# A change to a kernel

A Trainium2 kernel in raw Bass. Each change is traced through the code before it is run; then its result is given, and at the end why.

## The inputs

From the reference program:

~~~python
D_MODEL = 2048
BATCH = 1
SEQ = 256
DEPTH = 1
EPS = 1e-6
CHUNK = 128
A_GROUPS = 8
A_WIDTH = 1024
A_GROUP_DIM = A_WIDTH // A_GROUPS
B_WIDTH = 1024
SHORT_CONV = 3
ATTN_HEADS = 8
ATTN_HEAD_DIM = 128
C_WIDTH = ATTN_HEADS * ATTN_HEAD_DIM
IDX_HEADS = 16
IDX_HEAD_DIM = 64
TOPK_MAX = 256
Q_BLOCK = 128
NUM_BUCKETS = 32
MAX_DISTANCE = 128
NEG_INF = -1e30
SECTION_SIZES = (
    A_WIDTH, A_WIDTH, A_WIDTH,
    B_WIDTH, B_WIDTH, B_WIDTH, B_WIDTH,
    C_WIDTH, C_WIDTH, C_WIDTH, C_WIDTH,
    IDX_HEADS * IDX_HEAD_DIM, IDX_HEAD_DIM, IDX_HEADS,
    D_MODEL, D_MODEL, D_MODEL,
)
IN_COLS = 18512
kernel_name = "hybrid_gated_sgu_shortconv_dsa"
_drawn_inputs = setup_inputs
def setup_inputs(seed: int = 0) -> dict:
    key = jax.random.key(seed)
    ks = jax.random.split(key, 14)
    f32 = jnp.float32
    nrm = lambda k, shape, s: jax.random.normal(k, shape, f32) * s
    return {
        "x": nrm(ks[0], (BATCH, SEQ, D_MODEL), 1.0),
        "norm_g": 1.0 + nrm(ks[1], (DEPTH, D_MODEL), 0.02),
        "w_in": nrm(ks[2], (DEPTH, D_MODEL, IN_COLS), D_MODEL ** -0.5),
        "a_ws": nrm(ks[3], (DEPTH, A_GROUPS, CHUNK, CHUNK), CHUNK ** -0.5),
        "a_b": 1.0 + nrm(ks[4], (DEPTH, A_GROUPS, CHUNK), 0.1),
        "b_conv": nrm(ks[5], (DEPTH, SHORT_CONV, B_WIDTH), SHORT_CONV ** -0.5),
        "p_a": nrm(ks[6], (DEPTH, A_WIDTH, D_MODEL), A_WIDTH ** -0.5),
        "p_b": nrm(ks[7], (DEPTH, B_WIDTH, D_MODEL), B_WIDTH ** -0.5),
        "p_c": nrm(ks[8], (DEPTH, C_WIDTH, D_MODEL), C_WIDTH ** -0.5),
        "w_o": nrm(ks[9], (DEPTH, D_MODEL, D_MODEL), D_MODEL ** -0.5),
        "rel_bias": nrm(ks[10], (NUM_BUCKETS, ATTN_HEADS), 0.5),
        "final_g": 1.0 + nrm(ks[11], (D_MODEL,), 0.02),
    }
def setup_inputs(seed=0):
    import zlib
    import numpy as np
    out = dict(_drawn_inputs(seed))
    spreads = {}
    factors = {'norm_g': 3.01, 'final_g': 8.444, 'a_b': 5.079, 'rel_bias': 4.338}
    for name, (base, spread) in spreads.items():
        noise = np.random.default_rng([zlib.crc32(name.encode()), seed]).standard_normal(out[name].shape)
        drawn = base * np.exp(spread * noise) if base else spread * noise
        out[name] = __import__('jax').numpy.asarray(drawn.astype(out[name].dtype))
    for name, factor in factors.items():
        out[name] = (out[name] * factor).astype(out[name].dtype)
    return out
~~~

## The kernel

This version passes the check below. Parts that the changes do not touch are left out, as marked.

~~~python
from contextlib import ExitStack
import concourse.bass as bass
from concourse import mybir
F32 = mybir.dt.float32
F32R = mybir.dt.float32r
ACT = mybir.ActivationFunctionType
ALU = mybir.AluOpType
AX_X = mybir.AxisListType.X
P = 128
SEQ = 256
D = 2048
T = SEQ // P
KD = D // P
WIDTH = 1024
KW = WIDTH // P
HEADS = 8
IDX_HEADS = 16
IDX_DIM = 64
TOPK = 64
BUCKETS = 32
MAX_DISTANCE = 128
TAPS = 3
EPS = 1e-6
NEG = -1e30
TAKEN = -3e38
SCALE = float(P) ** -0.5
N = 512
RING = 4
KS = 2
SUB = KD // KS
SUBP = KW // KS
A_U, A_V, A_Z = 0, 1024, 2048
B_G, B_C, B_X, B_Z = 3072, 4096, 5120, 6144
C_Q, C_K, C_V, C_Z = 7168, 8192, 9216, 10240
I_Q, I_K = 11264, 12288
G_A, G_B, G_C = 12368, 14416, 16464
IKW = IDX_DIM + IDX_HEADS
PHASE1 = [(C_Z, 2), (I_Q, 2)]
PHASE2 = [(C_Q, 6), (B_G, 2)]
# ... lines 40 to 52 left out
SUBO = SUBP0 + 4 * 3 * SUBP
SUBS = SUBO + 4 * SUB
CH1, CH2, CH3, CH4, CH5, CH6, CH7, CHP, CHO = 1, 5, 13, 15, 19, 27, 35, 37, 49
Q, K, V, BG, BX, BZ = 0, 2, 4, 6, 8, 10
EARLY = 12
CZ, IQ, BC, AZ, YB, AU, AV, GB, GC, GA = 0, 2, 2, 2, 2, 4, 6, 6, 10, 14
KEEP = 18
def trunk(nc, x, norm_g, w_in, a_ws, a_b, b_conv, p_a, p_b, p_c, w_o, rel_bias, final_g,
          identity, flip, buckets, out):
    table_dram = nc.dram_tensor("bias_table", (HEADS, N), F32).ap()
# ... lines 63 to 67 left out
    with ExitStack() as ctx:
        def sb(name, shape, dt=F32):
            return ctx.enter_context(nc.sbuf_tensor(name, shape, dt))
        def sem(name):
            return ctx.enter_context(nc.semaphore(name))
# ... lines 73 to 75 left out
        hh = sb("hh", [P, KD, SEQ], F32R)
        hl = sb("hl", [P, KD, SEQ], F32R)
        guard = nc.sbuf_tensor("early", [P, T, EARLY * N], F32)
        early = guard.__enter__()
# ... lines 80 to 82 left out
        keep = sb("keep", [P, T, KEEP * N])
        ws_t = sb("ws_t", [P, KW, P])
        ident = sb("ident", [P, P])
# ... lines 86 to 89 left out
        stats = sb("stats", [P, 48])
        psum = ctx.enter_context(nc.psum_tensor("psum", [P, 8, N], F32))
        acc = [psum[:, t] for t in range(T)]
        bank = [psum[:, 2 + i] for i in range(6)]
        acc_p = [[psum[:, T * b + t] for t in range(T)] for b in range(3)]
        bank_m = [psum[:, 6 + i] for i in range(2)]
        def section(buf, slot, n=2):
            return buf[:, :, slot * N:(slot + n) * N]
        def chunk(buf, slot, t):
            return buf[:, t, bass.ds(slot * N, N)]
        def block(buf, slot, i):
            return buf[:, :, bass.ds(slot * N + i * P, P)]
        def blk(ap):
            return ap.rearrange("p (a c) -> p a c", c=P)
        x_s = section(keep, 4, 4)
        squared = section(keep, 0, 4)
        xg = section(keep, 12, 4)
        g_row = early[0:1, 1, 0:D]
        ones = early[0:1, 1, 2048:2048 + P]
        g_all = [psum[:, i] for i in (7, 6, 1, 0)]
        g_s = keep[:, 0, 8 * N:12 * N]
        diag = early[:, 1, 2560:2560 + T * P].rearrange("p (t c) -> p t c", t=T)
        ikw_acc = psum[0:IKW, 7, 0:SEQ]
        ws_s = early[:, 0, 0:KW * P]
        small = early[:, 0, 2048:2048 + P]
        onehot = early[0:BUCKETS, 0, 2560:2560 + N]
        rel = early[0:BUCKETS, 0, 3072:3072 + HEADS]
        table = early[0:HEADS, 0, 3584:3584 + N]
        flip_s = early[:, 0, 4096:4096 + P]
        iw_s = early[IDX_DIM:IKW, 0, 4608:4608 + SEQ]
        bias_rev = keep[:, 1, 8 * N:12 * N]
        bias = keep[:, 0, 8 * N:12 * N].rearrange("p (h s) -> p h s", h=HEADS)
        bias_m = keep[:, 0, 12 * N:18 * N].rearrange("p (h s) -> p h s", h=HEADS)
        score = keep[:, 0, 4 * N:4 * N + 384]
# ... lines 124 to 132 left out
        prob_t = keep[:, 1, 16 * N:16 * N + 384]
        nmax, rowsum, rrow = stats[:, 16:18], stats[:, 18:20], stats[:, 20:22]
        cg_s = early[:, 0, 0:N].rearrange("p (w t c) -> p w t c", w=2, t=T)
        conv_y = early[:, 0, N:N + SEQ]
        wsg = early[:, 0, 2 * N:2 * N + P]
        merged = section(keep, 0, 1)
        part = section(keep, 1, 1)
        x_o = section(keep, 2, 4)
        fg_all = keep[:, 0, 10 * N:14 * N]
        y_out = section(keep, 14, 4)
        ssq = stats[:, 24:32].rearrange("p (t c) -> p t c", t=T)
        var, root, inv, tmp2 = stats[:, 32:34], stats[:, 34:36], stats[:, 36:38], stats[:, 38:40]
        scratch = stats[:, 40:41]
        x_loaded = [sem(f"x_loaded{i}") for i in range(2 * T)]
        g_loaded = sem("g_loaded")
        ident_loaded, small_loaded = sem("ident_loaded"), sem("small_loaded")
        raw_loaded = [sem(f"raw_loaded{s}") for s in range(RING)]
        high_split = sem("high_split")
        low_split = sem("low_split")
        sub_used = sem("sub_used")
        tile0_done = sem("tile0_done")
        evac = [sem(f"evac{t}") for t in range(T)]
        sq_done, var_done, root_done = sem("sq_done"), sem("var_done"), sem("root_done")
        norm_step = sem("norm_step")
        const_ready, g_ready, g_copied, diag_ready = sem("const_ready"), sem("g_ready"), sem("g_copied"), sem("diag_ready")
        xt_done, hh_ready, hl_ready = sem("xt_done"), sem("hh_ready"), sem("hl_ready")
        xg_ready = [sem(f"xg_ready{t}") for t in range(T)]
        iws_ready, iwt_done, iw_ready = sem("iws_ready"), sem("iwt_done"), sem("iw_ready")
        small_done, small_ready, ws_masked = sem("small_done"), sem("small_ready"), sem("ws_masked")
        table_done, table_ready, table_stored = sem("table_done"), sem("table_ready"), sem("table_stored")
        bias_loaded, bias_done, bias_ready = sem("bias_loaded"), sem("bias_done"), sem("bias_ready")
        iq_ready, iqt_done, iqt_ready = sem("iq_ready"), sem("iqt_done"), sem("iqt_ready")
        index_done, relu_ready, score_step = sem("index_done"), sem("relu_ready"), sem("score_step")
        score_masked, top_step, mask_ready, bias_masked = sem("score_masked"), sem("top_step"), sem("mask_ready"), sem("bias_masked")
        silu_ready, gate_step = sem("silu_ready"), sem("gate_step")
        qk_ready, qkt_done, qkt_ready, logit_done = sem("qk_ready"), sem("qkt_done"), sem("qkt_ready"), sem("logit_done")
        soft_step, prob_ready, probt_done, probt_ready = sem("soft_step"), sem("prob_ready"), sem("probt_done"), sem("probt_ready")
        pv_done, yc_step = sem("pv_done"), sem("yc_step")
        cg_ready, cgt_done, conv_step = sem("cg_ready"), sem("cgt_done"), sem("conv_step")
# ... lines 172 to 181 left out
        def _(sp):
            for i in range(2 * T):
                t, half = i // 2, slice((i % 2) * WIDTH, (i % 2 + 1) * WIDTH)
                sp.dma_start(x_s[:, t, half], x_v[:, t, half]).then_inc(x_loaded[i], 16)
            for n in range(2):
                sp.dma_start(raw[:, n, 0:KW * IKW].rearrange("p (k c) -> p k c", k=KW),
                             w_in_v[:, n * KW:(n + 1) * KW, I_K:I_K + IKW]).then_inc(raw_loaded[n], 16)
            def load(n, slot, k0, weights, col):
                sp.wait_ge(low_split, n - RING + 1)
                sp.dma_start(raw[:, slot].rearrange("p (k c) -> p k c", k=KS),
                             weights[:, k0:k0 + KS, bass.ds(col, N)]).then_inc(raw_loaded[slot], 16)
# ... lines 193 to 219 left out
                t, half = i % T, slice((i // T) * WIDTH, (i // T + 1) * WIDTH)
                sp.wait_ge(y_ready[t], i // T + 1)
                sp.dma_start(out_v[:, t, half], y_out[:, t, half]).then_inc(stored, 16)
            sp.wait_ge(stored, 16 * 2 * T)
        @block_.gpsimd
        def _(pool):
            pool.dma_start(rel, rel_bias).then_inc(small_loaded, 16)
            pool.dma_start(small[0:KW], a_b[0]).then_inc(small_loaded, 16)
            pool.dma_start(small[KW:KW + TAPS * KW], b_conv[0].rearrange("r (k c) -> (r k) c", c=P)).then_inc(small_loaded, 16)
            pool.dma_start(onehot, buckets).then_inc(small_loaded, 16)
            pool.dma_start(flip_s, flip).then_inc(small_loaded, 16)
            pool.dma_start(ws_s.rearrange("p (g s) -> p g s", g=KW), a_ws[0].rearrange("g t s -> t g s")).then_inc(small_loaded, 16)
            for i in range(4):
                c = slice(i * N, (i + 1) * N)
                if i % 2 == 0:
                    pool.wait_ge(x_loaded[2 + i // 2], 16)
                pool.wait_ge(g_copied, i + 1)
                pool.tensor_tensor(xg[:, 1, c], x_s[:, 1, c], g_s[:, c], ALU.mult).then_inc(xg_ready[1], 1)
            pool.wait_ge(table_ready, 1)
            pool.dma_start(table_dram, table).then_inc(table_stored, 16)
            pool.wait_ge(table_stored, 16)
            pool.dma_start(bias_rev.rearrange("p (h s) -> p h s", h=HEADS),
                           bass.AP(table_dram.tensor, 0, [[1, P], [N, HEADS], [1, SEQ]])).then_inc(bias_loaded, 16)
            pool.wait_ge(small_ready, 4)
            pool.affine_select(out=ws_t[:], in_=ws_t[:], compare_op=ALU.is_ge, fill=0.0, base=0,
                               pattern=[[0, KW], [1, P]], channel_multiplier=-1).then_inc(ws_masked, 1)
            pool.wait_ge(score_step, 1 + 4 * HEADS)
            for i, c in enumerate((0, SEQ)):
                pool.affine_select(out=score[:, c:c + P], in_=score[:, c:c + P], compare_op=ALU.is_ge, fill=NEG,
                                   base=0, pattern=[[-1, P]], channel_multiplier=1).then_inc(score_masked, 1)
            pool.wait_ge(mask_ready, 1)
            for c in (0, SEQ):
                pool.affine_select(out=mask[:, c:c + P], in_=mask[:, c:c + P], compare_op=ALU.is_ge, fill=NEG,
                                   base=0, pattern=[[-1, P]], channel_multiplier=1).then_inc(bias_masked, 1)
            pool.wait_ge(bias_masked, 2)
            pool.wait_ge(bias_ready, 4)
            for h in range(HEADS):
                pool.tensor_tensor(bias_m[:, h, 0:P], bias[:, h, P:SEQ], mask[:, 0:P], ALU.add).then_inc(bias_masked, 1)
                pool.tensor_tensor(bias_m[:, h, P:], bias[:, h], mask[:, P:], ALU.add).then_inc(bias_masked, 1)
            pool.wait_ge(fg_loaded, 16)
            for j in range(4):
                for t in range(T):
                    c = slice(j * N, (j + 1) * N)
                    pool.wait_ge(xo_ready[t], j + 1)
                    pool.tensor_tensor(y_out[:, t, c], x_o[:, t, c], fg_all[:, c], ALU.mult).then_inc(xf_ready, 1)
        @block_.scalar
        def _(act):
            def split(n, slot, turn, width=KS * N):
                act.wait_ge(raw_loaded[slot], 16 * (turn + 1))
                act.copy(wh[:, slot, 0:width], raw[:, slot, 0:width]).then_inc(high_split, 1)
            def split_ahead(base, it, per, g):
                act.wait_ge(sub_used, base + per * it + g + 1)
                split(0, (SUB1 + g) % RING, (base - SUB1) // RING + (per // RING) * it + (SUB1 + g) // RING + 1)
            def move(q, dst):
                act.wait_ge(tile0_done, q)
                act.copy(dst, acc[0]).then_inc(evac[0], 1)
            act.dma_start(g_row, norm_g).then_inc(g_loaded, 16)
            act.dma_start(ident[:], identity).then_inc(ident_loaded, 16)
            act.wait_ge(const_ready, 2)
            act.activation(scratch, tmp2[:, 0:1], ACT.Sqrt)
            for t in range(T):
                for i in range(2):
                    if t == 0:
                        for c in range(2 * i, 2 * i + 2):
                            act.wait_ge(g_ready, c + 1)
                            act.copy(g_s[:, c * N:(c + 1) * N], g_all[c]).then_inc(g_copied, 1)
                    act.wait_ge(x_loaded[2 * t + i], 16)
                    half = slice(i * WIDTH, (i + 1) * WIDTH)
                    act.activation(squared[:, t, half], x_s[:, t, half], ACT.Square,
                                   accum_out=ssq[:, t, i:i + 1]).then_inc(sq_done, 1)
                act.wait_ge(var_done, 2 * t + 2)
                act.activation(root[:, t:t + 1], var[:, t:t + 1], ACT.Sqrt).then_inc(root_done, 1)
            for i in range(2 * KD // 4):
                t, k = i // 4, 4 * (i % 4)
                if i == 4:
                    for n in range(2):
                        split(n, n, 0, KW * IKW)
                act.wait_ge(xt_done, i + 1)
                act.copy(hh[:, k:k + 4, t * P:(t + 1) * P], blk(bank[i % 4])).then_inc(hh_ready, 1)
            for n in range(2, 4):
                split(n, n, 0)
            act.wait_ge(sub_used, 1)
            split(4, 0, 1)
            act.wait_ge(sub_used, 2)
            act.mul(iw_s, ikw_acc[IDX_DIM:IKW], IDX_HEADS ** -0.5 * IDX_DIM ** -0.5).then_inc(iws_ready, 1)
            act.copy(ik_t[0:IDX_DIM], ikw_acc[0:IDX_DIM]).then_inc(evac[0], 1)
            split(5, 1, 1)
            act.wait_ge(small_done, 3)
            act.copy(ab_t[:], bank[1][:, 0:KW]).then_inc(small_ready, 1)
            act.copy(conv_t[:], bank[1][:, KW:KW + TAPS * KW].rearrange("p (r k) -> p r k", r=TAPS)).then_inc(small_ready, 1)
            for i in range(2):
                act.copy(ws_t[:, 4 * i:4 * i + 4], blk(bank[2 + i])).then_inc(small_ready, 1)
            act.wait_ge(table_done, 1)
            act.copy(table, bank[4][0:HEADS]).then_inc(table_ready, 1)
            act.wait_ge(iwt_done, 1)
            act.copy(iw[:], bank[0][:, 0:T * IDX_HEADS].rearrange("p (t h) -> p t h", t=T)).then_inc(iw_ready, 1)
            with act.Fori(0, 4) as c:
                for g in range(SUB):
# ... lines 318 to 321 left out
            for i in range(4):
                act.copy(keep[:, 0, (8 + i) * N:(9 + i) * N], bank[i]).then_inc(bias_ready, 1)
            with act.Fori(0, 8) as c:
                for g in range(SUB):
                    if g == 0:
                        act.copy(iq_s, block(keep, IQ, c)).then_inc(iq_ready, 1)
                    if g == 2:
                        act.wait_ge(iqt_done, c + 1)
                        act.copy(iq_t, bank[0][:, 0:SEQ]).then_inc(iqt_ready, 1)
                    if g == 4:
                        act.wait_ge(index_done, c + 1)
# ... lines 333 to 337 left out
            for c in range(2):
                for g in range(SUB):
                    if c == 0 and g == 1:
                        act.activation(section(keep, CZ), section(keep, CZ), ACT.Silu).then_inc(silu_ready, 1)
                    if g == SUB - 1:
                        move(CH3 + c, chunk(keep, BC + c, 0))
# ... lines 344 to 350 left out
            act.wait_ge(evac[0], CH5)
            act.activation(section(early, BZ), section(early, BZ), ACT.Silu).then_inc(silu_ready, 1)
            with act.Fori(0, 8) as c:
                for g in range(SUB):
                    if g == 0:
                        for w, slot in enumerate((Q, K)):
                            act.copy(qk_s[:, w], block(early, slot, c)).then_inc(qk_ready, 1)
                    if g == 2:
                        act.wait_ge(qkt_done, c + 1)
                        act.copy(qk_t, bank[0]).then_inc(qkt_ready, 1)
                    if g == 4:
                        act.wait_ge(soft_step, 4 * c + 4)
# ... lines 363 to 369 left out
            act.wait_ge(evac[0], CH6)
            act.activation(section(keep, AZ), section(keep, AZ), ACT.Silu).then_inc(silu_ready, 1)
            with act.Fori(0, 8) as c:
                for g in range(SUB):
                    if g == 0:
                        for w, slot in enumerate((BX, BG)):
                            act.copy(cg_s[:, w], block(early, slot, c)).then_inc(cg_ready, 1)
                    if g == 3:
                        act.copy(wsg, ws_t[:, bass.ds(c, 1)].rearrange("p a t -> p (a t)")).then_inc(wsg_ready, 1)
                    if g == SUB - 1:
                        move(CH6 + c, chunk(keep, GC + c, 0))
                    split_ahead(SUB6, c, SUB, g)
            for c in range(2):
                for g in range(SUB):
                    n = SUB * c + g
                    if n % 2:
                        i = n // 2
                        act.wait_ge(yt_done, i + 1)
                        act.copy(yh[:, 2 * i:2 * i + 2], bank[i % 2].rearrange("p (k t) -> p k t", k=2)).then_inc(yh_ready, 1)
                    if n % 4 == 2:
                        k = n // 2 - 1
# ... lines 391 to 400 left out
            def high_merged(j, i):
                act.wait_ge(mt_done, 2 * j + i + 1)
                act.copy(hh[:, bass.ds(4 * j + 2 * i, 2)], bank_m[i].rearrange("p (k t) -> p k t", k=2)).then_inc(mh_ready, 1)
            def outputs(j, first):
                for n in range(3 * SUBP):
                    if n % SUBP == 0:
                        gate = (GC, GA, GB)[n // SUBP]
                        here = keep[:, :, bass.ds((gate + j) * N, N)]
                        act.activation(here, here, ACT.Sigmoid).then_inc(sig_ready, 1)
                    if n in (2, 3) and not first:
                        high_merged(j - 1, n - 2)
                    split_ahead(SUBP0, j, 3 * SUBP, n)
# ... lines 413 to 415 left out
            def squares(j):
                for t in range(T):
                    act.wait_ge(xo_ready[t], j + 1)
                    act.activation(part[:, t], x_o[:, t, bass.ds(j * N, N)], ACT.Square,
                                   accum_out=ssq[:, t, bass.ds(j, 1)]).then_inc(ssq_ready, 1)
# ... lines 421 to 433 left out
            squares(3)
            act.wait_ge(var_done, 2 * T + 1)
            act.activation(root, var, ACT.Sqrt).then_inc(root_done, 1)
            act.wait_ge(xf_ready, 4 * T)
            act.wait_ge(inv_ready, T + 1)
# ... lines 439 to 442 left out
        def _(dve):
            def split(n, slot, width=KS * N):
                dve.wait_ge(high_split, n + 1)
                dve.tensor_tensor(wl[:, slot, 0:width], raw[:, slot, 0:width], wh[:, slot, 0:width].bitcast(F32),
                                  ALU.subtract).then_inc(low_split, 1)
            def split_ahead(base, it, per, g):
                split(base + per * it + g + RING, (SUB1 + g) % RING)
            def move(q, last, dst):
                dve.wait_ge(sub_used, last + 1)
                dve.tensor_copy(dst, acc[1]).then_inc(evac[1], 1)
            steps, invs = [0], [0]
            def rsqrt(cols):
                v, r, i, s = (a[:, cols] for a in (var, root, inv, tmp2))
                for op in (lambda: dve.reciprocal(i, r),
                           lambda: dve.tensor_tensor(s, i, i, ALU.mult),
                           lambda: dve.tensor_tensor(s, s, v, ALU.mult),
                           lambda: dve.tensor_scalar(s, s, -0.5, 1.5, ALU.mult, ALU.add)):
                    op().then_inc(norm_step, 1)
                    steps[0] += 1
                    dve.wait_ge(norm_step, steps[0])
                invs[0] += 1
                dve.tensor_tensor(i, i, s, ALU.mult).then_inc(inv_ready, 1)
                dve.wait_ge(inv_ready, invs[0])
            dve.memset(tmp2, 1.0).then_inc(const_ready, 1)
            dve.memset(ones, 1.0).then_inc(const_ready, 1)
            def variance(t):
                dve.wait_ge(sq_done, 2 * t + 1)
                dve.tensor_scalar(tmp2[:, t:t + 1], ssq[:, t, 0:1], 1.0 / D, EPS, ALU.mult, ALU.add).then_inc(var_done, 1)
                dve.wait_ge(sq_done, 2 * t + 2)
                dve.wait_ge(var_done, 2 * t + 1)
                dve.scalar_tensor_tensor(var[:, t:t + 1], ssq[:, t, 1:2], 1.0 / D, tmp2[:, t:t + 1],
                                         ALU.mult, ALU.add).then_inc(var_done, 1)
            def diagonal(t):
                dve.wait_ge(root_done, t + 1)
                dve.wait_ge(var_done, 2 * t + 2)
                rsqrt(slice(t, t + 1))
                if t == 0:
                    dve.wait_ge(ident_loaded, 16)
                dve.tensor_scalar(diag[:, t], ident[:], inv[:, t:t + 1], None, ALU.mult).then_inc(diag_ready, 1)
            dve.wait_ge(const_ready, 2)
            for i in range(4):
                c = slice(i * N, (i + 1) * N)
                if i % 2 == 0:
                    dve.wait_ge(x_loaded[i // 2], 16)
                dve.wait_ge(g_copied, i + 1)
                dve.tensor_tensor(xg[:, 0, c], x_s[:, 0, c], g_s[:, c], ALU.mult).then_inc(xg_ready[0], 1)
                if i == 1:
                    variance(0)
                if i == 2:
                    diagonal(0)
            variance(1)
            diagonal(1)
            for i in range(2 * KD // 4):
                t, k = i // 4, 4 * (i % 4)
                if i == 4:
                    for n in range(2):
                        split(n, n, KW * IKW)
                dve.wait_ge(hh_ready, i + 1)
                dve.tensor_tensor(hl[:, k:k + 4, t * P:(t + 1) * P], blk(bank[i % 4]),
                                  hh[:, k:k + 4, t * P:(t + 1) * P].bitcast(F32), ALU.subtract).then_inc(hl_ready, 1)
            for n in range(2, 4):
                split(n, n)
            split(4, 0)
            dve.wait_ge(evac[0], 1)
            dve.tensor_copy(ik_t[IDX_DIM:P], ik_t[0:IDX_DIM]).then_inc(evac[1], 1)
            split(5, 1)
            dve.memset(score, 0.0).then_inc(score_step, 1)
            with dve.Fori(0, 4) as c:
                for g in range(SUB):
                    if g == SUB - 1:
                        move(0, SUB1 + SUB * c + g, chunk(keep, CZ + c, 1))
                    split_ahead(SUB1, c, SUB, g)
            with dve.Fori(0, 8) as c:
                for g in range(SUB):
                    if g == 5:
                        for h in range(2):
                            dve.wait_ge(relu_ready, 2 * c + h + 1)
                            for t, s in enumerate((slice(0, P), slice(P, 384))):
                                if t == 0:
                                    dve.wait_ge(score_step, 4 * c + 2 * h + 1)
                                dve.scalar_tensor_tensor(score[:, s], relu[:, h, s], iw[:, t, bass.ds(2 * c + h, 1)],
                                                         score[:, s], ALU.mult, ALU.add).then_inc(score_step, 1)
                    if g == SUB - 1:
                        move(0, SUB2 + SUB * c + g, chunk(early, c, 1))
# ... lines 527 to 541 left out
            dve.wait_ge(top_step, 2 * 2 * TOPK // 8)
            dve.tensor_scalar(mask, score, 0.5 * TAKEN, NEG, ALU.is_gt, ALU.mult).then_inc(mask_ready, 1)
            with dve.Fori(0, 4) as c:
                for g in range(SUB):
# ... lines 546 to 549 left out
            dve.wait_ge(evac[1], CH5)
            dve.tensor_tensor(section(early, BX), section(early, BX), section(keep, BC), ALU.mult).then_inc(gate_step, 1)
            dve.wait_ge(silu_ready, 2)
            dve.tensor_tensor(section(early, BG), section(early, BG), section(early, BZ), ALU.mult).then_inc(gate_step, 1)
            dve.wait_ge(bias_masked, 2 + 2 * HEADS)
            with dve.Fori(0, 8) as c:
                for g in range(SUB):
                    if g == 3:
                        dve.wait_ge(logit_done, c + 1)
                        dve.scalar_tensor_tensor(logit, bank[1][:, 0:384], SCALE,
                                                 bias_m[:, bass.ds(c, 1)].rearrange("p a s -> p (a s)"),
                                                 ALU.mult, ALU.add).then_inc(soft_step, 1)
                        dve.wait_ge(soft_step, 4 * c + 1)
                        dve.reduce_max(tmp2[:, 0:1], logit[:, 0:P], AX_X).then_inc(soft_step, 1)
                        dve.reduce_max(tmp2[:, 1:2], logit[:, P:], AX_X).then_inc(soft_step, 1)
                        dve.wait_ge(soft_step, 4 * c + 3)
                        dve.tensor_scalar(nmax, tmp2, -1.0, None, ALU.mult).then_inc(soft_step, 1)
                    if g == 5:
                        dve.wait_ge(probt_done, c + 1)
# ... lines 569 to 571 left out
                    if g == 7:
                        dve.wait_ge(pv_done, c + 1)
                        dve.wait_ge(yc_step, 3 * c + 1)
                        for t in range(T):
                            here = keep[:, t, bass.ds(CZ * N + c * P, P)]
                            dve.scalar_tensor_tensor(here, bank[3][:, t * P:(t + 1) * P], rrow[:, t:t + 1], here,
                                                     ALU.mult, ALU.mult).then_inc(yc_step, 1)
                    if g == SUB - 1:
                        move(0, SUB5 + SUB * c + g, chunk(keep, AZ + c, 1))
                    split_ahead(SUB5, c, SUB, g)
            dve.wait_ge(silu_ready, 3)
            dve.tensor_tensor(section(keep, AU), section(keep, AU), section(keep, AZ), ALU.mult).then_inc(gate_step, 1)
            dve.wait_ge(gate_step, 3)
            with dve.Fori(0, 8) as c:
                for g in range(SUB):
                    if g == 2:
                        dve.wait_ge(cgt_done, c + 1)
                        tap = [conv_t[:, r, bass.ds(c, 1)] for r in range(TAPS)]
                        dve.tensor_scalar(conv_y, bank[0][:, 0:SEQ], tap[2], None, ALU.mult).then_inc(conv_step, 1)
                        for r in range(1, TAPS):
                            dve.wait_ge(conv_step, 4 * c + r)
# ... lines 593 to 625 left out
            def low_merged(j, i):
                dve.wait_ge(mh_ready, 2 * j + i + 1)
                here = bass.ds(4 * j + 2 * i, 2)
                dve.tensor_tensor(hl[:, here], bank_m[i].rearrange("p (k t) -> p k t", k=2), hh[:, here].bitcast(F32),
                                  ALU.subtract).then_inc(ml_ready, 1)
            def outputs(j, first):
                for n in range(3 * SUBP):
                    if n in (2, 3) and not first:
                        low_merged(j - 1, n - 2)
                    if n % SUBP == SUBP - 1:
# ... lines 636 to 639 left out
                        dve.wait_ge(tile0_done, CHP + 3 * j + b)
                        dve.tensor_tensor(dst[:, 0], acc_p[b][0], keep[:, 0, bass.ds((gate + j) * N, N)], ALU.mult).then_inc(evac[0], 1)
                        dve.wait_ge(sub_used, SUBP0 + 3 * SUBP * j + n + 1)
                        dve.tensor_tensor(dst[:, 1], acc_p[b][1], keep[:, 1, bass.ds((gate + j) * N, N)], ALU.mult).then_inc(evac[1], 1)
                        for t in range(T if b else 0):
                            dve.wait_ge(evac[t], CHP + 3 * j + b + 1)
# ... lines 646 to 653 left out
            def residual(j, t):
                here = x_o[:, t, bass.ds(j * N, N)]
                dve.tensor_tensor(here, psum[:, bass.ds(T * j + t, 1)].rearrange("p a n -> p (a n)"), here,
                                  ALU.add).then_inc(xo_ready[t], 1)
# ... lines 658 to 679 left out
            dve.wait_ge(ssq_ready, T * 4)
            dve.reduce_sum(tmp2, ssq, AX_X).then_inc(norm_step, 1)
            steps[0] += 1
            dve.wait_ge(norm_step, steps[0])
            dve.tensor_scalar(var, tmp2, 1.0 / D, EPS, ALU.mult, ALU.add).then_inc(var_done, 1)
            dve.wait_ge(root_done, T + 1)
            dve.wait_ge(var_done, 2 * T + 1)
            rsqrt(slice(0, T))
            dve.wait_ge(xf_ready, 4 * T)
            for i in range(2):
                here = y_out[:, 1, i * WIDTH:(i + 1) * WIDTH]
                dve.tensor_scalar(here, here, inv[:, 1:2], None, ALU.mult).then_inc(y_ready[1], 1)
        @block_.tensor
        def _(pe):
            def product(n, slot, g, last, high, low, k0, q, width=N, ks=KS, free=None, dst=acc):
                pe.wait_ge(low_split, n + 1)
                w_h, w_l = (w[:, slot, 0:ks * width].rearrange("p (k c) -> p k c", k=ks) for w in (wh, wl))
                for t in range(T):
# ... lines 698 to 700 left out
                    for j in range(ks):
                        h, l = high[:, k0 + j, tok], low[:, k0 + j, tok]
                        start, stop = g == 0 and j == 0, last and j == ks - 1
                        to = dst[t][:, 0:width]
                        pe.matmul(to, h, w_h[:, j], start=start, stop=False)
                        pe.matmul(to, h, w_l[:, j], start=False, stop=False)
                        mm = pe.matmul(to, l, w_h[:, j], start=False, stop=stop)
                    if last and t == 0:
                        mm.then_inc(tile0_done, 1)
                mm.then_inc(sub_used, 1)
            def transpose(dst, src):
                return pe.transpose(dst, src, ident[:])
            pe.wait_ge(const_ready, 2)
            pe.wait_ge(g_loaded, 16)
            for i in range(4):
                pe.matmul(g_all[i], ones, g_row[:, i * N:(i + 1) * N], start=True, stop=True).then_inc(g_ready, 1)
            for i in range(2 * KD // 4):
                t, k = i // 4, 4 * (i % 4)
                if k == 0:
                    pe.wait_ge(diag_ready, t + 1)
                pe.wait_ge(xg_ready[t], i % 4 + 1)
                if t == 1:
                    pe.wait_ge(hl_ready, i - 3)
                for j in range(4):
                    mm = pe.matmul(bank[i % 4][:, j * P:(j + 1) * P], xg[:, t, (k + j) * P:(k + j + 1) * P], diag[:, t],
                                   start=True, stop=True)
                mm.then_inc(xt_done, 1)
            for k in range(KD):
                n, i = k // KW, k % KW
                if i == 0:
                    pe.wait_ge(low_split, n + 1)
                if k % 4 == 0:
                    pe.wait_ge(hl_ready, KD // 4 + k // 4 + 1)
                w_h, w_l = (w[:, n, i * IKW:(i + 1) * IKW] for w in (wh, wl))
                pe.matmul(ikw_acc, w_h, hh[:, k], start=k == 0, stop=False)
                pe.matmul(ikw_acc, w_l, hh[:, k], start=False, stop=False)
                mm = pe.matmul(ikw_acc, w_h, hl[:, k], start=False, stop=k == KD - 1)
                if k == KW - 1:
                    mm.then_inc(sub_used, 1)
            mm.then_inc(sub_used, 1)
            some = KW + TAPS * KW
            pe.wait_ge(small_loaded, 16 * 6)
            pe.transpose(bank[1][:, 0:some], small[0:some], ident[0:some, 0:some]).then_inc(small_done, 1)
            for i in range(2):
                for j in range(4):
                    mm = transpose(bank[2 + i][:, j * P:(j + 1) * P], ws_s[:, (4 * i + j) * P:(4 * i + j + 1) * P])
                mm.then_inc(small_done, 1)
            pe.matmul(bank[4][0:HEADS], rel, onehot, start=True, stop=True).then_inc(table_done, 1)
            pe.wait_ge(iws_ready, 1)
            for t in range(T):
                mm = pe.transpose(bank[0][:, t * IDX_HEADS:(t + 1) * IDX_HEADS], iw_s[:, t * P:(t + 1) * P],
                                  ident[IDX_DIM:IKW, IDX_DIM:IKW])
            mm.then_inc(iwt_done, 1)
            with pe.Fori(0, 4) as c:
                for g in range(SUB):
# ... lines 756 to 758 left out
            for i in range(4):
                mm = pe.matmul(bank[i], flip_s, bias_rev[:, i * N:(i + 1) * N], start=True, stop=True)
            mm.then_inc(bias_done, 1)
            with pe.Fori(0, 8) as c:
                for g in range(SUB):
                    product(SUB2 + SUB * c + g, (SUB1 + g) % RING, g, g == SUB - 1, hh, hl, KS * g, CH2 + c, free=evac)
                    if g == 1:
                        pe.wait_ge(bias_ready, 4)
                        pe.wait_ge(iq_ready, c + 1)
                        for t in range(T):
                            mm = transpose(bank[0][:, t * P:(t + 1) * P], iq_s[:, t])
                        mm.then_inc(iqt_done, 1)
                    if g == 3:
                        pe.wait_ge(iqt_ready, c + 1)
                        for h in range(2):
                            half = slice(h * IDX_DIM, (h + 1) * IDX_DIM)
                            pe.matmul(bank[1 + h][:, 0:P], iq_t[half, 0:P], ik_t[half, 0:P], start=True, stop=True)
                            mm = pe.matmul(bank[1 + h][:, P:384], iq_t[half, P:SEQ], ik_t[half], start=True, stop=True)
                        mm.then_inc(index_done, 1)
            for c in range(2):
                for g in range(SUB):
# ... lines 780 to 783 left out
            with pe.Fori(0, 8) as c:
                for g in range(SUB):
                    product(SUB5 + SUB * c + g, (SUB1 + g) % RING, g, g == SUB - 1, hh, hl, KS * g, CH5 + c, free=evac)
                    if g == 1:
                        pe.wait_ge(qk_ready, 2 * c + 2)
                        for w in range(2):
                            for t in range(T):
                                mm = transpose(bank[0][:, (2 * w + t) * P:(2 * w + t + 1) * P], qk_s[:, w, t])
                        mm.then_inc(qkt_done, 1)
                    if g == 2:
                        pe.wait_ge(qkt_ready, c + 1)
                        pe.matmul(bank[1][:, 0:P], qk_t[:, 0:P], qk_t[:, SEQ:SEQ + P], start=True, stop=True)
                        pe.matmul(bank[1][:, P:384], qk_t[:, P:SEQ], qk_t[:, SEQ:], start=True,
                                  stop=True).then_inc(logit_done, 1)
                    if g == 4:
                        pe.wait_ge(prob_ready, 2 * c + 2)
                        for i in range(3):
                            mm = transpose(bank[2][:, i * P:(i + 1) * P], prob[:, i * P:(i + 1) * P])
                        mm.then_inc(probt_done, 1)
                    if g == 6:
                        pe.wait_ge(probt_ready, c + 1)
# ... lines 805 to 807 left out
                        pe.matmul(bank[3][:, P:SEQ], prob_t[:, SEQ:384], v[1], start=False,
                                  stop=True).then_inc(pv_done, 1)
            with pe.Fori(0, 8) as c:
                for g in range(SUB):
# ... lines 812 to 836 left out
            def transpose_merged(j):
                pe.wait_ge(merge_ready, T * j + T)
                for i in range(2):
                    for k in range(2):
                        for t in range(T):
                            mm = transpose(bank_m[i][:, (2 * k + t) * P:(2 * k + t + 1) * P],
                                           merged[:, t, (2 * i + k) * P:(2 * i + k + 1) * P])
                    mm.then_inc(mt_done, 1)
            def outputs(j, first):
                for n in range(3 * SUBP):
                    b, g = n // SUBP, n % SUBP
                    free = evac if b == 0 or not first else None
                    product(SUBP0 + 3 * SUBP * j + n, (SUB1 + n) % RING, g, g == SUBP - 1, yh, yl,
                            b * KW + KS * g, CHP + 3 * j + b - (0 if first else 2), free=free, dst=acc_p[b])
                    if n == 1 and not first:
                        transpose_merged(j - 1)
# ... lines 853 to 856 left out
            def acc_o(j):
                return [psum[:, bass.ds(T * j + t, 1)].rearrange("p a n -> p (a n)") for t in range(T)]
# ... lines 859 to 868 left out
def yl_after(i):
    n = 2 * i + 1
    return (n + 1) // 2 + (n + 2) // 4
_INS = ['x', 'norm_g', 'w_in', 'a_ws', 'a_b', 'b_conv', 'p_a', 'p_b', 'p_c', 'w_o', 'rel_bias', 'final_g']
def _constants():
    import numpy as np
    eye = np.eye(P, dtype=np.float32)
    dist = np.maximum(SEQ - 1 - np.arange(N), 0)
    exact = BUCKETS // 2
    large = exact + (np.log(np.maximum(dist, 1) / exact) / np.log(MAX_DISTANCE / exact) * (BUCKETS - exact)).astype(np.int64)
    bucket = np.where(dist < exact, dist, np.minimum(large, BUCKETS - 1))
    onehot = (np.arange(BUCKETS)[:, None] == bucket[None]).astype(np.float32)
    return {"identity": eye, "flip": np.ascontiguousarray(eye[::-1]), "buckets": onehot}
def kernel(**inputs):
    import numpy as np
    import concourse.bacc as bacc
    from concourse.bass_utils import run_bass_kernel_spmd
    nc = bacc.Bacc("TRN2", target_bir_lowering=False, num_devices=1)
    arrays = {name: np.ascontiguousarray(inputs[name]) for name in _INS}
    arrays.update(_constants())
    args = [nc.dram_tensor(name, a.shape, F32, kind="ExternalInput").ap() for name, a in arrays.items()]
    out = nc.dram_tensor("out", (1, SEQ, D), F32, kind="ExternalOutput").ap()
    trunk(nc, *args, out)
    r = run_bass_kernel_spmd(nc, [arrays], core_ids=[0])
    return r.results[0]["out"]
~~~

## The check

Each version is built for the chip and then run in the instruction-level simulator with its race detector on. The run must end, and the outputs must be finite and agree with the reference within bounds. A version can fail by a data race, a semaphore race, a deadlock, NaN or inf, wrong values, a read of memory that it has not written, or a refusal by the build. The simulator fills memory that was never written with NaN and refuses most reads of bytes that still belong to an earlier tile.

## Change 1, to the kernel above

~~~diff
--- before.py
+++ after.py
@@ -24,6 +24,7 @@
 NEG = -1e30
 TAKEN = -3e38
 SCALE = float(P) ** -0.5
+WARM_UP = 16
 N = 512
 RING = 4
 KS = 2
@@ -103,12 +104,11 @@
             return ap.rearrange("p (a c) -> p a c", c=P)
         x_s = section(keep, 4, 4)
         squared = section(keep, 0, 4)
-        xg = section(keep, 12, 4)
-        g_row = early[0:1, 1, 0:D]
-        ones = early[0:1, 1, 2048:2048 + P]
-        g_all = [psum[:, i] for i in (7, 6, 1, 0)]
-        g_s = keep[:, 0, 8 * N:12 * N]
-        diag = early[:, 1, 2560:2560 + T * P].rearrange("p (t c) -> p t c", t=T)
+        diag = early[:, 1, 0:T * P].rearrange("p (t c) -> p t c", t=T)
+        g_s = early[0:KD, 1, N:N + P]
+        g_t = early[:, 1, 2 * N:2 * N + KD]
+        one = early[:, 1, 3 * N:3 * N + 1]
+        scratch = early[:, 1, 3 * N + 1:3 * N + 2]
         ikw_acc = psum[0:IKW, 7, 0:SEQ]
         ws_s = early[:, 0, 0:KW * P]
         small = early[:, 0, 2048:2048 + P]
@@ -142,7 +142,6 @@
         y_out = section(keep, 14, 4)
         ssq = stats[:, 24:32].rearrange("p (t c) -> p t c", t=T)
         var, root, inv, tmp2 = stats[:, 32:34], stats[:, 34:36], stats[:, 36:38], stats[:, 38:40]
-        scratch = stats[:, 40:41]
         x_loaded = [sem(f"x_loaded{i}") for i in range(2 * T)]
         g_loaded = sem("g_loaded")
         ident_loaded, small_loaded = sem("ident_loaded"), sem("small_loaded")
@@ -154,9 +153,8 @@
         evac = [sem(f"evac{t}") for t in range(T)]
         sq_done, var_done, root_done = sem("sq_done"), sem("var_done"), sem("root_done")
         norm_step = sem("norm_step")
-        const_ready, g_ready, g_copied, diag_ready = sem("const_ready"), sem("g_ready"), sem("g_copied"), sem("diag_ready")
+        const_ready, gt_done, gt_ready, diag_ready = sem("const_ready"), sem("gt_done"), sem("gt_ready"), sem("diag_ready")
         xt_done, hh_ready, hl_ready = sem("xt_done"), sem("hh_ready"), sem("hl_ready")
-        xg_ready = [sem(f"xg_ready{t}") for t in range(T)]
         iws_ready, iwt_done, iw_ready = sem("iws_ready"), sem("iwt_done"), sem("iw_ready")
         small_done, small_ready, ws_masked = sem("small_done"), sem("small_ready"), sem("ws_masked")
         table_done, table_ready, table_stored = sem("table_done"), sem("table_ready"), sem("table_stored")
@@ -229,12 +227,6 @@
             pool.dma_start(onehot, buckets).then_inc(small_loaded, 16)
             pool.dma_start(flip_s, flip).then_inc(small_loaded, 16)
             pool.dma_start(ws_s.rearrange("p (g s) -> p g s", g=KW), a_ws[0].rearrange("g t s -> t g s")).then_inc(small_loaded, 16)
-            for i in range(4):
-                c = slice(i * N, (i + 1) * N)
-                if i % 2 == 0:
-                    pool.wait_ge(x_loaded[2 + i // 2], 16)
-                pool.wait_ge(g_copied, i + 1)
-                pool.tensor_tensor(xg[:, 1, c], x_s[:, 1, c], g_s[:, c], ALU.mult).then_inc(xg_ready[1], 1)
             pool.wait_ge(table_ready, 1)
             pool.dma_start(table_dram, table).then_inc(table_stored, 16)
             pool.wait_ge(table_stored, 16)
@@ -273,29 +265,36 @@
             def move(q, dst):
                 act.wait_ge(tile0_done, q)
                 act.copy(dst, acc[0]).then_inc(evac[0], 1)
-            act.dma_start(g_row, norm_g).then_inc(g_loaded, 16)
             act.dma_start(ident[:], identity).then_inc(ident_loaded, 16)
-            act.wait_ge(const_ready, 2)
-            act.activation(scratch, tmp2[:, 0:1], ACT.Sqrt)
+            act.dma_start(g_s, norm_g.rearrange("o (k c) -> (o k) c", c=P)).then_inc(g_loaded, 16)
+            act.wait_ge(const_ready, 1)
+            act.activation(scratch, one, ACT.Sqrt)
+            def root_of(t):
+                act.wait_ge(var_done, 2 * t + 2)
+                act.activation(root[:, t:t + 1], var[:, t:t + 1], ACT.Sqrt).then_inc(root_done, 1)
             for t in range(T):
                 for i in range(2):
-                    if t == 0:
-                        for c in range(2 * i, 2 * i + 2):
-                            act.wait_ge(g_ready, c + 1)
-                            act.copy(g_s[:, c * N:(c + 1) * N], g_all[c]).then_inc(g_copied, 1)
                     act.wait_ge(x_loaded[2 * t + i], 16)
                     half = slice(i * WIDTH, (i + 1) * WIDTH)
                     act.activation(squared[:, t, half], x_s[:, t, half], ACT.Square,
                                    accum_out=ssq[:, t, i:i + 1]).then_inc(sq_done, 1)
-                act.wait_ge(var_done, 2 * t + 2)
-                act.activation(root[:, t:t + 1], var[:, t:t + 1], ACT.Sqrt).then_inc(root_done, 1)
+                if t == 0:
+                    root_of(0)
+                    act.wait_ge(gt_done, 1)
+                    act.copy(g_t, bank[5][:, 0:KD]).then_inc(gt_ready, 1)
+            act.wait_ge(gt_ready, 1)
             for i in range(2 * KD // 4):
                 t, k = i // 4, 4 * (i % 4)
+                if i == 1:
+                    root_of(1)
                 if i == 4:
                     for n in range(2):
                         split(n, n, 0, KW * IKW)
                 act.wait_ge(xt_done, i + 1)
-                act.copy(hh[:, k:k + 4, t * P:(t + 1) * P], blk(bank[i % 4])).then_inc(hh_ready, 1)
+                for j in range(4):
+                    last = act.activation(hh[:, k + j, t * P:(t + 1) * P], bank[i % 4][:, j * P:(j + 1) * P], ACT.Copy,
+                                        scale=g_t[:, k + j:k + j + 1])
+                last.then_inc(hh_ready, 1)
             for n in range(2, 4):
                 split(n, n, 0)
             act.wait_ge(sub_used, 1)
@@ -463,8 +462,7 @@
                 invs[0] += 1
                 dve.tensor_tensor(i, i, s, ALU.mult).then_inc(inv_ready, 1)
                 dve.wait_ge(inv_ready, invs[0])
-            dve.memset(tmp2, 1.0).then_inc(const_ready, 1)
-            dve.memset(ones, 1.0).then_inc(const_ready, 1)
+            dve.memset(one, 1.0).then_inc(const_ready, 1)
             def variance(t):
                 dve.wait_ge(sq_done, 2 * t + 1)
                 dve.tensor_scalar(tmp2[:, t:t + 1], ssq[:, t, 0:1], 1.0 / D, EPS, ALU.mult, ALU.add).then_inc(var_done, 1)
@@ -479,27 +477,23 @@
                 if t == 0:
                     dve.wait_ge(ident_loaded, 16)
                 dve.tensor_scalar(diag[:, t], ident[:], inv[:, t:t + 1], None, ALU.mult).then_inc(diag_ready, 1)
-            dve.wait_ge(const_ready, 2)
-            for i in range(4):
-                c = slice(i * N, (i + 1) * N)
-                if i % 2 == 0:
-                    dve.wait_ge(x_loaded[i // 2], 16)
-                dve.wait_ge(g_copied, i + 1)
-                dve.tensor_tensor(xg[:, 0, c], x_s[:, 0, c], g_s[:, c], ALU.mult).then_inc(xg_ready[0], 1)
-                if i == 1:
-                    variance(0)
-                if i == 2:
-                    diagonal(0)
-            variance(1)
-            diagonal(1)
+            variance(0)
+            diagonal(0)
+            dve.wait_ge(gt_ready, 1)
             for i in range(2 * KD // 4):
                 t, k = i // 4, 4 * (i % 4)
+                if i == 1:
+                    variance(1)
+                    diagonal(1)
                 if i == 4:
                     for n in range(2):
                         split(n, n, KW * IKW)
                 dve.wait_ge(hh_ready, i + 1)
-                dve.tensor_tensor(hl[:, k:k + 4, t * P:(t + 1) * P], blk(bank[i % 4]),
-                                  hh[:, k:k + 4, t * P:(t + 1) * P].bitcast(F32), ALU.subtract).then_inc(hl_ready, 1)
+                for j in range(4):
+                    last = dve.scalar_tensor_tensor(hl[:, k + j, t * P:(t + 1) * P], bank[i % 4][:, j * P:(j + 1) * P],
+                                                    g_t[:, k + j:k + j + 1],
+                                                    hh[:, k + j, t * P:(t + 1) * P].bitcast(F32), ALU.mult, ALU.subtract)
+                last.then_inc(hl_ready, 1)
             for n in range(2, 4):
                 split(n, n)
             split(4, 0)
@@ -710,19 +704,19 @@
                 mm.then_inc(sub_used, 1)
             def transpose(dst, src):
                 return pe.transpose(dst, src, ident[:])
-            pe.wait_ge(const_ready, 2)
+            pe.wait_ge(ident_loaded, 16)
+            for i in range(WARM_UP):
+                transpose(bank[4][:, 0:P], ident[:])
             pe.wait_ge(g_loaded, 16)
-            for i in range(4):
-                pe.matmul(g_all[i], ones, g_row[:, i * N:(i + 1) * N], start=True, stop=True).then_inc(g_ready, 1)
+            pe.transpose(bank[5][:, 0:KD], g_s, ident[0:KD, 0:KD]).then_inc(gt_done, 1)
             for i in range(2 * KD // 4):
                 t, k = i // 4, 4 * (i % 4)
                 if k == 0:
                     pe.wait_ge(diag_ready, t + 1)
-                pe.wait_ge(xg_ready[t], i % 4 + 1)
                 if t == 1:
                     pe.wait_ge(hl_ready, i - 3)
                 for j in range(4):
-                    mm = pe.matmul(bank[i % 4][:, j * P:(j + 1) * P], xg[:, t, (k + j) * P:(k + j + 1) * P], diag[:, t],
+                    mm = pe.matmul(bank[i % 4][:, j * P:(j + 1) * P], x_s[:, t, (k + j) * P:(k + j + 1) * P], diag[:, t],
                                    start=True, stop=True)
                 mm.then_inc(xt_done, 1)
             for k in range(KD):
~~~

### Trace

1. Hunks in order.
- `WARM_UP = 16` is added.
- `xg`, `g_row`, `ones`, `g_all` and the old `g_s` go. `diag` moves to `early[:, 1, 0:256]`. New: `g_s` `early[0:16, 1, 512:640]`, `g_t` columns 1024:1040, `one` 1536, `scratch` 1537.
- `g_ready`, `g_copied` and `xg_ready` go; `gt_done` and `gt_ready` arrive.
- Pool loses its `xg` loop.
- ScalarE loads `norm_g` as [16,128], takes `root_of`, copies bank[5] to `g_t`, and writes `hh` by four scaled Copy activations.
- VectorE memsets `one` only, moves `variance(1)`/`diagonal(1)` to trip i=1, and writes `hl` by four `scalar_tensor_tensor`.
- TensorE waits for `ident`, does 16 transposes into bank[4], transposes `g_s` into bank[5], and multiplies `x_s` instead of `xg`.

2. Space and overlap in `early[:, 1]`: diag 0:256, g_s 512:640, g_t 1024:1040, one 1536, scratch 1537 are disjoint, all inside 6144 columns. The gpsimd loads that raise `small_loaded` (`flip_s` among them) and `iw_s`, `table` sit in `early[:, 0]`. No new allocation is made.

3. Does `g_t` hold the right values? `norm_g` is (1, 2048); `"o (k c) -> (o k) c"` gives 16 rows of 128, so row k, column c is g[128k+c]. `pe.transpose(bank[5][:, 0:KD], g_s, ident[0:KD, 0:KD])` turns [16,128] into [128,16]; the 16-row identity matches the contraction. `hh[:, k + j]` has feature 128(k+j)+c on partition c, and its scale is `g_t[:, k + j:k + j + 1]`. Trip i=0 uses columns 0..3, i=3 uses 12..15, i=7 (t=1, k=12) 12..15 again. The product is x·inv·g, as before, in another order of multiplication.

4. Is the sign of `hl` right? ALU.mult then ALU.subtract gives bank·g − hh, the residual wanted. The ScalarE affine is one fp32 fma per the Trainium skill's ScalarE page, so with bias 0 both engines form the same fp32 product before `hh` is rounded to its dtype. Operand shapes are all [128,128] with a [128,1] scalar. The VectorE op has only one PSUM tensor input (bank), and `hh` and `g_t` both start at partition 0. Scale as a `[128,1]` pointer is a form the same page gives for ACTIVATE, and Copy is one of its functions.

5. Producers of each new operand. `one`: VectorE memset, `const_ready` 1; ScalarE waits for 1. `ident`: TensorE waits `ident_loaded` 16. `g_s`: `g_loaded` 16. `g_t`: written by ScalarE, then `act.wait_ge(gt_ready, 1)` on ScalarE itself and `dve.wait_ge(gt_ready, 1)`; the same-engine read-after-write is thus covered by a semaphore. `tmp2` loses its memset; is it read unwritten? `variance` writes `tmp2[:, t:t+1]`, waits `var_done` 2t+1, then reads; `rsqrt` writes `s` before reading it. `scratch` had read `tmp2`, now reads `one`.

6. TensorE now reads `x_s` with no `x_loaded` wait. Is the load ordered? For t=0, `diag_ready` 1 follows `root_done` 1, which follows `var_done` 2, which follows `sq_done` 2, whose Squares waited `x_loaded[0]` and `[1]`. For t=1 at i=4, `diag_ready` 2 follows `var_done` 4, `sq_done` 4, and so `x_loaded[2]` and `[3]`. The chain closes it.

7. Who overwrites `x_s` (keep slots 4..7) afterwards? VectorE's `memset(score)` comes after `hh_ready` 8, which needs `xt_done` 8, the last TensorE read. ScalarE writes after its loop likewise hold `xt_done` 8. The gpsimd `bias_rev` lies in slots 8..11, clear of `x_s`; its removed `xg` loop leaves no reader of `xg`.

8. Deadlock walk. ScalarE: Squares t=0 (`sq_done` 2), `root_of(0)` waits `var_done` 2, given by `variance(0)`. It then waits `gt_done`; TensorE reaches that after two DMAs, needing neither of the other engines. Squares t=1 bring `sq_done` 4. Trip i=0: TensorE has `diag_ready` 1, `xt_done` 1; ScalarE `hh_ready` 1; VectorE `hl_ready` 1. Trip i=1: ScalarE waits `var_done` 4 in `root_of(1)`; VectorE, past i=0, issues `variance(1)` with `sq_done` 4 already reached. `root_done` 2 then frees `diagonal(1)`, giving `diag_ready` 2. ScalarE meanwhile waits only `xt_done` 2, which TensorE gives without `diag_ready` 2. At i=4 TensorE needs `hl_ready` 1; at i=7, 4. Both splits at i=4 occur in the same order, ScalarE first. No cycle appears.

9. Semaphore counts: `var_done` 4, `root_done` 2, `inv_ready` 2 before the tail, so the tail's `2 * T + 1` = 5 and `T + 1` = 3 still fit. `norm_step` stays with `steps`, 8 in both orders. `hh_ready` and `hl_ready` rise once per four ops, totals 8; `hl_ready` waits `KD // 4 + k // 4 + 1` = 5..8 match. Each of the four ops in a group runs on one engine whose queue is strict FIFO, and the increment sits on the last one; that first three have also landed rests on in-order completion on that engine, which the old multi-op groups on ScalarE (two Square halves, separate increments) do not show. The Trainium skill's VectorE page warns that a dependent op directly behind is not safe; here the dependents wait on the last op's increment, with full ops between, so its caveat is not met for j=0..2. For ScalarE the skill's PSUM page states strict FIFO and its ScalarE page an overlap of about 93 ns between back-to-back activations, and the reader waits for the fourth.

10. PSUM banks. Warm-up writes bank[4] (physical 6) only, all by TensorE, no reader; the later `bank[4][0:HEADS]` matmul has start=True on the same in-order engine. bank[5] is physical 7, shared with `ikw_acc`. Could the first ikw matmul collide with ScalarE's read for `g_t`? It waits `hl_ready` 5, which needs `hh_ready` 5, issued after that copy on ScalarE and after `gt_ready`. Its start=True also clears the bits. Banks 0 and 1 lose their `g_all` use, harmless to `acc`. For bank[i % 4], ScalarE's four reads precede `hh_ready`, VectorE's four precede `hl_ready`, and TensorE reuses the bank at i=4 only after `hl_ready` 1.

11. Reuse of `early[:, 1]`: the first printed writer is VectorE's `move(..., chunk(early, c, 1))` in phase 2. By then `hh_ready` 8 covers TensorE's diag reads, ScalarE's `g_t` reads and its scratch write; `gt_done` covers the `g_s` read. Left-out lines might name `scratch` or a removed semaphore; the printed lines show no other use.

12. Weighing: no fault found in ordering, counts, shapes or values. The riskiest new access is TensorE's read of `x_s[:, t, ...]` without its own load wait, closed by `pe.wait_ge(diag_ready, t + 1)`; next is bank 7's double use, closed by `hl_ready` 5. The remaining doubt is the builder's acceptance of the Copy activation with a pointer scale into an F32R output, and unseen lines. The forecast is a pass.

Verdict before the run: it passes the check (chance of passing: 88 in 100).

### Result

The version passed the check.

## Why change 1 passed

A near version deadlocked:

~~~text
DeadlockException: Deadlock detected!
simulate(): machine quiescent with 11 timeline(s) still parked — deadlock:
  Core 0: DVE waits for ACT, ACT waits for DVE.
  The program has branches, so an instruction said to be still to come may never run.
  Core 0: DVE is stuck at I-2146 (TensorScalarPtr, kernel.py:489): hh_ready (Sem126) is 0 and must be >= 1. ACT I-1159 (Activation, kernel.py:291) would add 1, but comes 5 instructions after I-1153, where ACT is stuck; 7 more instructions would add to it.
[cut]
~~~

From that version to this one:

~~~diff
--- before.py
+++ after.py
@@ -270,4 +270,7 @@
             act.wait_ge(const_ready, 1)
             act.activation(scratch, one, ACT.Sqrt)
+            def root_of(t):
+                act.wait_ge(var_done, 2 * t + 2)
+                act.activation(root[:, t:t + 1], var[:, t:t + 1], ACT.Sqrt).then_inc(root_done, 1)
             for t in range(T):
                 for i in range(2):
@@ -276,7 +279,6 @@
                     act.activation(squared[:, t, half], x_s[:, t, half], ACT.Square,
                                    accum_out=ssq[:, t, i:i + 1]).then_inc(sq_done, 1)
-                act.wait_ge(var_done, 2 * t + 2)
-                act.activation(root[:, t:t + 1], var[:, t:t + 1], ACT.Sqrt).then_inc(root_done, 1)
                 if t == 0:
+                    root_of(0)
                     act.wait_ge(gt_done, 1)
                     act.copy(g_t, bank[5][:, 0:KD]).then_inc(gt_ready, 1)
@@ -284,4 +286,6 @@
             for i in range(2 * KD // 4):
                 t, k = i // 4, 4 * (i % 4)
+                if i == 1:
+                    root_of(1)
                 if i == 4:
                     for n in range(2):
~~~

The order could most easily have broken where `variance(1)` and `diagonal(1)` moved into VectorE's trip `i == 1`, after trip 0's `dve.wait_ge(hh_ready, i + 1)`. `hh_ready` 1 comes from ScalarE's trip 0, so ScalarE must finish that trip before it waits for `var_done` 4. The line that secures this is `if i == 1: root_of(1)` in ScalarE's loop.

The near version kept `act.wait_ge(var_done, 2 * t + 2)` in the `t` loop. At t=1 it needs 4, while VectorE has given only the 2 of `variance(0)` and will not reach `variance(1)` until `hh_ready` is 1. The message shows VectorE stuck with "hh_ready (Sem126) is 0 and must be >= 1", and says that I-1159 would add 1 but comes 5 instructions after I-1153, where ACT is stuck. The print cuts the semaphore ACT waits for; it is likely `var_done` at 4.

In the passing version trip 0 needs only `gt_ready` 1 and `xt_done` 1. TensorE gives the latter from `diag_ready` 1. Then VectorE passes trip 0, `variance(1)` brings `var_done` 4, `root_of(1)` brings `root_done` 2, and `diagonal(1)` brings `diag_ready` 2 for TensorE's i=4. The rule, that each queue's waits are met in program order and a cycle of them never ends, comes from the code and the message.

The trace in hindsight. The forecast was right. Step 8 decided it: it walks trips 0 and 1 and finds that `root_of(1)` waits only after `hh_ready` 1 is given, the very cycle of the near version. One phrase in it is false: TensorE reaches `gt_done` "needing neither of the other engines". Both loads it waits for, of `ident` and `g_s`, are issued by ScalarE, though before any ScalarE wait, so the conclusion stands. The recounted numbers hold: `var_done` 4 before the tail's 5, `norm_step` 8, `hl_ready` waits 5 to 8, bank[5] as physical bank 7. The result settles step 12's doubt on the builder's acceptance of the Copy activation with `scale=g_t[...]` into an F32R output. Step 11 left the unseen lines open; the build and run met no fault there. Behaviour on a chip: not run.

To carry over. When a producer's work is moved behind a later wait on one engine, walk every partner engine's waits to see that the consumer's wait for that work moved behind the signal the producer now needs first; here `root_of(1)` had to follow ScalarE's trip 0.
